# A change to a kernel

A Trainium2 kernel in Tile. Each change is traced through the code before it is run; then its result is given, and at the end why.

## The inputs

From the reference program:

~~~python
D_MODEL = 1024
BATCH = 1
SEQ = 1024
DEPTH = 1
DN_HEADS = 8
DN_HEAD_DIM = 128
DN_W = DN_HEADS * DN_HEAD_DIM
DN_CONV = 4
DN_CHUNK = 64
NSA_HEADS = 16
NSA_GROUPS = 4
NSA_REP = NSA_HEADS // NSA_GROUPS
NSA_HEAD_DIM = 64
NSA_W = NSA_HEADS * NSA_HEAD_DIM
NSA_KV_W = NSA_GROUPS * NSA_HEAD_DIM
CMP_LEN = 32
CMP_STRIDE = 16
CMP_HIDDEN = 2 * NSA_HEAD_DIM
SLC_LEN = 64
SLC_TOPK = 8
WINDOW = 256
ATT_QBLK = 128
SLC_QBLK = 64
D_FF = 4 * D_MODEL
IN_WIDTH = 4 * DN_W + 2 * DN_HEADS + NSA_W + 6 * NSA_KV_W + 3 * NSA_HEADS + 2 * D_MODEL
EPS = 1e-6
NEG = -1e30
FORCE = 1e9
kernel_name = "hybrid_gdn_nsa_parallel_block"
_drawn_inputs = setup_inputs
def setup_inputs(seed: int = 0) -> dict:
    key = jax.random.key(seed)
    ks = jax.random.split(key, 24)
    f32 = jnp.float32
    L = DEPTH
    def nrm(k, shape, scale):
        return jax.random.normal(k, shape, f32) * scale
    def gain(k, n):
        return 1.0 + 0.02 * jax.random.normal(k, (L, n), f32)
    dt = jnp.exp(jax.random.uniform(ks[4], (L, DN_HEADS), f32, math.log(1e-3), math.log(1e-1)))
    flat = CMP_LEN * NSA_HEAD_DIM
    return {
        "x": nrm(ks[0], (BATCH, SEQ, D_MODEL), 1.0),
        "norm_mix": gain(ks[1], D_MODEL),
        "w_in": nrm(ks[2], (L, D_MODEL, IN_WIDTH), D_MODEL ** -0.5),
        "dn_conv": nrm(ks[3], (L, DN_CONV, 3 * DN_W), DN_CONV ** -0.5),
        "dn_a_log": jnp.log(jax.random.uniform(ks[5], (L, DN_HEADS), f32, 1.0, 16.0)),
        "dn_dt_bias": dt + jnp.log(-jnp.expm1(-dt)),
        "dn_out_norm": gain(ks[6], DN_HEAD_DIM),
        "nsa_q_norm": gain(ks[7], NSA_HEAD_DIM),
        "nsa_k_norm_cmp": gain(ks[8], NSA_HEAD_DIM),
        "nsa_k_norm_slc": gain(ks[9], NSA_HEAD_DIM),
        "nsa_k_norm_win": gain(ks[10], NSA_HEAD_DIM),
        "cmp_pos_k": nrm(ks[11], (L, CMP_LEN, NSA_HEAD_DIM), 0.1),
        "cmp_w1_k": nrm(ks[12], (L, flat, CMP_HIDDEN), flat ** -0.5),
        "cmp_w2_k": nrm(ks[13], (L, CMP_HIDDEN, NSA_HEAD_DIM), CMP_HIDDEN ** -0.5),
        "cmp_pos_v": nrm(ks[14], (L, CMP_LEN, NSA_HEAD_DIM), 0.1),
        "cmp_w1_v": nrm(ks[15], (L, flat, CMP_HIDDEN), flat ** -0.5),
        "cmp_w2_v": nrm(ks[16], (L, CMP_HIDDEN, NSA_HEAD_DIM), CMP_HIDDEN ** -0.5),
        "w_proj_dn": nrm(ks[17], (L, DN_W, D_MODEL), DN_W ** -0.5),
        "w_proj_nsa": nrm(ks[18], (L, NSA_W, D_MODEL), NSA_W ** -0.5),
        "w_out": nrm(ks[19], (L, D_MODEL, D_MODEL), D_MODEL ** -0.5),
        "norm_mlp": gain(ks[20], D_MODEL),
        "w_up": nrm(ks[21], (L, D_MODEL, D_FF), D_MODEL ** -0.5),
        "w_down": nrm(ks[22], (L, D_FF, D_MODEL), D_FF ** -0.5),
    }
def setup_inputs(seed=0):
    import zlib
    import numpy as np
    out = dict(_drawn_inputs(seed))
    spreads = {}
    factors = {'norm_mix': 4.202,
     'dn_out_norm': 8.0,
     'nsa_q_norm': 8.0,
     'nsa_k_norm_cmp': 107.304,
     'nsa_k_norm_slc': 24.492,
     'nsa_k_norm_win': 25.612,
     'cmp_pos_k': 8.0,
     'cmp_pos_v': 26.704,
     'norm_mlp': 12.792}
    for name, (base, spread) in spreads.items():
        noise = np.random.default_rng([zlib.crc32(name.encode()), seed]).standard_normal(out[name].shape)
        drawn = base * np.exp(spread * noise) if base else spread * noise
        out[name] = __import__('jax').numpy.asarray(drawn.astype(out[name].dtype))
    for name, factor in factors.items():
        out[name] = (out[name] * factor).astype(out[name].dtype)
    return out
~~~

## The kernel

This version passes the check below. Parts that the changes do not touch are left out, as marked.

~~~python
from contextlib import ExitStack
from types import SimpleNamespace
import numpy as np
import concourse.bass as bass
import concourse.tile as tile
from concourse import mybir
from concourse._compat import with_exitstack
F32 = mybir.dt.float32
F32R = mybir.dt.float32r
BF16 = mybir.dt.bfloat16
AF = mybir.ActivationFunctionType
OP = mybir.AluOpType
AX = mybir.AxisListType
PSUM = bass.MemoryType.PSUM
DRAM = bass.MemoryType.DRAM
S = 1024
D = 1024
NT = 8
NDN = 8
NG = 4
NCMP = 63
DFF = 4096
EPS = 1e-6
BIG = 1e35
FLT_MIN = 1.17549435e-38
ASTR = 128 * 128 + 128
# ... lines 27 to 33 stand in the diff
    f = np.float32
    p = np.arange(128)[:, None]
    c = np.arange(128)[None, :]
    same = (p // CH) == (c // CH)
    ident = (p == c).astype(f)
    tri = (same & (p <= c)).astype(f)
    blk = same.astype(f)
    i, j = p % CH, np.arange(CH)[None, :]
    m1 = np.where(j < i, 0, 1e30).astype(f)
    m2 = np.where(i <= j, 0, -1e30).astype(f)
    l1 = ((i // 32 == j // 32) & (i // 16 != j // 16)).astype(f)
    l2 = (i // 32 != j // 32).astype(f) + 0 * m1
    d = p + 896 - np.arange(1024)[None, :]
    msel = np.where(d >= 0, 0, BIG).astype(f)
    d = p + 256 - np.arange(384)[None, :]
    mwin = np.where((d >= 0) & (d < 256), 0, BIG).astype(f)
# ... lines 50 to 58 stand in the diff
    hot = ((((p >= 80) & (p < 92)) | ((p >= 96) & (p < 112))) & (p % 4 == r)).astype(f)
    anyv = (pos[:, :, 0] >= 31).astype(f)
    j = np.arange(16)[None, None, :]
    bt = pos // 64
    forced = (j == 0) | (j == bt)
    okm = ((j <= bt) & ~forced).astype(f).reshape(128, 128)
    addm = np.where(forced, 1e9, np.where(j <= bt, 0.0, -1e30)).astype(f).reshape(128, 128)
    def far(pos):
        v = np.stack([-f(slope(h)) * (pos - 512).astype(f) for h in range(16)]).reshape(4, 4, -1)
        out = []
        for _ in range(3):
            hi = (v.view(np.uint32) & np.uint32(0xFFFFF000)).view(f)
            out.append(hi)
            v = v - hi
        return np.concatenate(out, 1)
    kx = np.zeros((4, 2, 64, 1024), f)
    kx[:, 0, 0:16] = np.where(np.arange(1024)[None] // 64 == np.arange(16)[:, None], 1e30, 0)
    kx[:, :, 16:28] = far(np.arange(1024))[:, None]
    kx[:, 0, 49:64:2] = kx[:, 0, 1:16:2]
    kx[:, 1, 48:64] = kx[:, 0, 0:16]
    for br in range(2):
        for hl in range(2):
            kx[:, br, 32 + 8 * hl + 4 * br:36 + 8 * hl + 4 * br] = -1.0
    kcc = np.zeros((4, 32, 256), f)
    kcc[:, 0:3] = far(np.arange(64) * 16 + 31).reshape(4, 3, 256)
# ... lines 84 to 90 stand in the diff
        for k in names:
            at[k] = (i, o, parts[k].shape[1])
            o += parts[k].shape[1]
        packs.append(np.ascontiguousarray(np.concatenate([parts[k] for k in names], axis=1)))
    return packs, at, kx, kcc
def prep(I):
    f = np.float32
    I = {k: np.asarray(v, dtype=f) for k, v in I.items()}
    con = np.ascontiguousarray
    def units(w, n):
        k, c = w.shape
        return con(w.reshape(k // 128, 128, n, c // n).transpose(2, 1, 0, 3))
    w = I["w_in"][0]
    dn = np.concatenate([w[:, s * 1024 + h * 128:s * 1024 + (h + 1) * 128] for h in range(8) for s in range(4)], 1)
    gt = w[:, 6720:8768]
    sm = np.concatenate([w[:, 4096:4112], w[:, 6672:6720]], 1)
    nb = np.concatenate([w[:, 5648:5904], w[:, 6160:6416], w[:, 5904:6160], w[:, 6416:6672], w[:, 4112:5136]], 1)
    nb = nb.reshape(4, 2, 128, 8, 256).transpose(3, 0, 2, 1, 4)
    pn = I["w_proj_nsa"][0].reshape(4, 2, 2, 64, 1024).transpose(0, 2, 1, 3, 4).reshape(1024, 1024)
    conv = I["dn_conv"][0].T.reshape(24, 128, 4).transpose(1, 0, 2).reshape(128, 96)
    twice = [np.concatenate([I[n][0], I[n][0]])[:, None] for n in ("nsa_q_norm", "nsa_k_norm_slc", "nsa_k_norm_win")]
    cst, _, kx, kcc = constants()
    cols = np.concatenate([I["norm_mix"][0].reshape(8, 128).T, I["norm_mlp"][0].reshape(8, 128).T,
                           I["dn_out_norm"][0][:, None]] + twice + [conv], 1)
    rows = np.concatenate([I["dn_a_log"][0], I["dn_dt_bias"][0], I["nsa_k_norm_cmp"][0]])[None]
    cw1, cpos = [], []
    for n in ("k", "v"):
        cw1.append(I["cmp_w1_" + n][0].reshape(4, 4, 128, 128).transpose(0, 2, 1, 3))
        cpos.append(I["cmp_pos_" + n][0].reshape(16, 128).T)
    cw1, cpos = np.stack(cw1), np.stack(cpos)
    cw2 = np.stack([I[n][0] for n in ("cmp_w2_k", "cmp_w2_v")])
    wd = I["w_down"][0].reshape(32, 128, 2, 512).transpose(0, 2, 1, 3)
    return dict(
        x=con(I["x"][0].T.reshape(8, 128, 1024)), w_dn=units(dn, 32), w_gt=units(gt, 16), w_sm=units(sm, 1)[0], w_cp=units(w[:, 5136:5648], 4), w_nb=con(nb),
        w_pd=units(I["w_proj_dn"][0], 8), w_pn=units(pn, 8), w_o=units(I["w_out"][0], 8), w_u=units(I["w_up"][0], 32),
        w_d=con(wd), cols=con(cols), rows=con(rows), cw1=con(cw1), cpos=con(cpos), cw2=con(cw2),
        cst0=cst[0], cst1=cst[1], cst2=cst[2], kx=kx, kcc=kcc)
@with_exitstack
def body(ctx: ExitStack, tc: tile.TileContext, A, out):
    nc = tc.nc
    V, SC, GP, PE, SY = nc.vector, nc.scalar, nc.gpsimd, nc.tensor, nc.sync
    _, AT, _, _ = constants()
    PL, stacks = SimpleNamespace(), {}
    def pool(n, bufs=1, side="left", **kw):
        stacks[n] = ExitStack()
        setattr(PL, n, stacks[n].enter_context(tc.tile_pool(name=n, bufs=bufs, side=side, **kw)))
    def bank(n, bufs):
        pool(n, bufs, space=PSUM)
    def shut(*names):
        for n in names:
            stacks.pop(n).close()
    cp = ctx.enter_context(tc.tile_pool(name="consts", bufs=1))
    wp = ctx.enter_context(tc.tile_pool(name="wp", bufs=1))
    pool("cq")
    dr = ctx.enter_context(tc.tile_pool(name="scratch", bufs=1, space=DRAM))
    def f(ap):
        return ap.bitcast(F32) if ap.dtype == F32R else ap
    def act(o, i, fn=AF.Copy, **kw):
        return SC.activation(o, i, fn, **kw)
    def mm(o, l, r, start, stop):
        return PE.matmul(o, l, r, start=start, stop=stop, skip_group_check=True)
    def dup(ap, n):
        p = ap.shape[0]
        return ap.rearrange("p (n d) -> p n d", n=n).unsqueeze(2).to_broadcast([p, n, 2, 64])
# ... lines 155 to 157 left out
    def gemm(ps, ks):
        n = len(ks)
        for i, (lh, ll, rh, rl) in enumerate(ks):
            mm(ps, lh, rh, i == 0, False)
            mm(ps, lh, rl, False, False)
            mm(ps, ll, rh, False, i == n - 1)
# ... lines 164 to 168 left out
    def K(n):
        i, o, w = AT[n]
        return cst[i][:, o:o + w]
# ... lines 172 to 183 left out
    for half in range(2):
        for k in range(8):
            xs.append(PL.pa.tile([128, 512], F32, name=f"x{half}{k}"))
# ... lines 187 to 192 left out
    ident = K("ident")
# ... lines 194 to 196 left out
    GP.memset(mhalf, -0.5)
    def rsqrt(o, ss, scale, eps):
        n = ss.shape[1]
        V.tensor_scalar(o, ss, scale, eps, op0=OP.mult, op1=OP.add)
        GP.tensor_tensor(o, o, mhalf[:ss.shape[0], :n], OP.pow)
    def root_rows(sa, ps, tag, sb, r4):
        p = ps.tile([128, 512], F32, name=tag)
        for i in range(4):
            mm(p[:, i:i + 1], sa[:, i * 128:(i + 1) * 128], K("ones")[:, 0:1], True, True)
        rsqrt(r4, p[:, 0:4], 1.0 / D, EPS)
        d = sb.tile([128, 4, 128], F32, name="rd", bufs=1)
        V.tensor_tensor(d, ident.unsqueeze(1).to_broadcast([128, 4, 128]),
                        r4.unsqueeze(2).to_broadcast([128, 4, 128]), OP.mult)
        p = ps.tile([128, 512], F32, name=tag)
        mm(p, K("ones"), flat(d), True, True)
# ... lines 212 to 229 left out
    def unit(src):
        ks = []
        for i in range(2):
            wr = wp.tile([128, 4, 128], F32, name="wr", bufs=3)
            SY.dma_start(wr, src[:, 4 * i:4 * i + 4])
            ks += parts(wr)
        return ks
    hh = PL.hp.tile([128, 8, S], F32R, name="hh")
    hl = PL.hp.tile([128, 8, S], F32R, name="hl")
    def proj(ps, ks, half):
        sl = slice(half * 512, (half + 1) * 512)
        gemm(ps, [(ks[k][0], ks[k][1], hh[:, k, sl], hl[:, k, sl]) for k in range(8)])
    HALF = [slice(0, 512), slice(512, 1024)]
# ... lines 243 to 247 left out
        return PL.ga.tile([128, w], F32, name="g")
# ... lines 249 to 251 left out
    def at(step, rank, fn, *args):
        due.append((step, rank, len(due), fn, args))
# ... lines 254 to 261 left out
    def x_sums(half):
        sa = [PL.pa.tile([128, 512], F32, name=f"sa{i}") for i in range(2)]
        for k in range(8):
# ... lines 265 to 269 left out
            (GP if half or k >= 4 else V).tensor_tensor(sa[k // 4], sa[k // 4], sq, OP.add)
# ... lines 271 to 278 left out
    def cp_out(u, half, ps):
        x = CX["x", u]
        for q, o in ((slice(0, 64), 0), (slice(64, 128), G1 - 1)):
# ... lines 282 to 308 left out
    gq = PL.cq.tile([128, 2, NT, NG, 8], F32, name="gq")
# ... lines 310 to 316 left out
    def gating():
        pb = PL.pb
        ext = PL.pt.tile([128, NT, 64], F32, name="tp")
        for t in range(NT):
            PE.transpose(ext[:, t, :], exT[:, t * 128:(t + 1) * 128], ident[:64, :64])
        act(gates, ext[:, :, 16:64], AF.Tanh, scale=0.5)
        V.tensor_scalar(gates, gates, 0.5, 0.5, op0=OP.mult, op1=OP.add)
        gv = gates.rearrange("p t (h c) -> p t h c", c=3)
        V.tensor_tensor(gv[:, :, :, 0], gv[:, :, :, 0], K("anyv").unsqueeze(2).to_broadcast([128, 8, 16]), OP.mult)
        for qb in range(4):
            sl = pb.tile([128, 4, 32], F32, name="sl", bufs=2)
            V.tensor_copy(sl, ident[:, 32 * qb:32 * qb + 32].unsqueeze(1).to_broadcast([128, 4, 32]))
            pg = PL.ps.tile([128, NT, 4, 4, 3], F32, name="s")
            mm(pg.rearrange("p t g r c -> p (t g r c)"), sl.rearrange("p a b -> p (a b)"),
               gates.rearrange("p t c -> p (t c)"), True, True)
            for hf in range(2):
                for br in range(2):
                    o = slice(64 * hf, 64 * hf + 64)
# ... lines 335 to 338 left out
        V.tensor_scalar(beta, th, 0.5, 0.5, op0=OP.mult, op1=OP.add)
        V.tensor_scalar(hbeta, th, 0.25, 0.25, op0=OP.mult, op1=OP.add)
        xa = pb.tile([128, 8, NT], F32, name="xa")
        V.tensor_tensor(xa, ext[:, :, 8:16].rearrange("p t h -> p h t"),
                        rows[:, 8:16].unsqueeze(2).to_broadcast([128, 8, NT]), OP.add)
# ... lines 344 to 350 left out
        V.tensor_scalar(s1, e, 2.0, None, op0=OP.add)
# ... lines 352 to 359 left out
        V.scalar_tensor_tensor(ln, ln, 1.0, s1, op0=OP.add, op1=OP.mult)
        V.tensor_scalar(ln, ln, 2.0, None, op0=OP.mult)
        V.scalar_tensor_tensor(ln, xa, 0.0, ln, op0=OP.max, op1=OP.add)
        V.tensor_tensor(ln, ln, na.unsqueeze(2).to_broadcast([128, 8, NT]), OP.mult)
        pg = PL.pc.tile([128, 64], F32, name="c")
        mm(pg, K("tri"), ln.rearrange("p h t -> p (h t)"), True, True)
        act(gc, pg.rearrange("p (h t) -> p h t", t=NT))
        pg = PL.pc.tile([128, 64], F32, name="c")
        mm(pg, K("blk"), ln.rearrange("p h t -> p (h t)"), True, True)
# ... lines 369 to 373 left out
        PE.transpose(pg, gc.rearrange("p h t -> p (h t)"), ident)
# ... lines 375 to 377 left out
    kcb = PL.cq.tile([128, NG, 128], F32, name="kcb")
    vcb = PL.cq.tile([128, NG, 128], F32, name="vcb")
# ... lines 380 to 384 left out
        ps = gtile()
# ... lines 386 to 393 left out
    def cmp_hidden(u, i):
# ... lines 395 to 400 left out
        for j in range(4):
            l = 8 * i + 2 * j
            mm(CX["h", u], w1[:, j, :], x.rearrange("p (g c) -> p g c", g=2)[:, :, l:l + 16 * (NCMP - 1) + 1:16],
               i == 0 and j == 0, i == 3 and j == 3)
        if u % 2 == 0:
# ... lines 406 to 409 left out
            V.tensor_tensor(t_ if i else p, w1,
                            CX["pos", v][:, 4 * i:4 * i + 4].unsqueeze(2).to_broadcast([128, 4, 128]), OP.mult)
            if i:
                V.tensor_tensor(p, p, t_, OP.add)
    def cmp_act(u):
        pb = PL.pb
        bp = PL.pc.tile([128, 1], F32, name="c")
        for j in range(4):
            mm(bp, CX["pb", u][:, j, :], K("ones")[:, 0:1], j == 0, j == 3)
# ... lines 419 to 432 left out
    def cmp_out(u):
        pb = PL.pb
        pc = PL.pc.tile([128, 4, 64], F32, name="c")
        for o in (0, 64) if u else (0,):
            for g in range(NG):
                mm(pc[o:o + NCMP, g, :], CX["b", u][:, g // 2, g % 2, :], CX["w2", u], True, True)
        if u == 1:
            GP.memset(vcb, 0.0)
# ... lines 441 to 451 left out
        V.tensor_tensor(kr[:NCMP], kr[:NCMP], rk[:NCMP].unsqueeze(2).to_broadcast([NCMP, 4, 64]), OP.mult)
        V.tensor_tensor(kr[:NCMP], kr[:NCMP], rows[:NCMP, 16:80].unsqueeze(1).to_broadcast([NCMP, 4, 64]), OP.mult)
        kcs = pb.tile([64, NG, 2, 64], F32, name="pt")
        GP.memset(kcs, 0.0)
        V.tensor_copy(kcs[:NCMP], dup(kr[:NCMP].rearrange("p a b -> p (a b)"), 4))
        CX["kcs"] = kcs
    def cmp_keys():
        pt = PL.pc.tile([128, 4, 64], F32, name="c")
        for g in range(NG):
            PE.transpose(pt[:, g, :], CX["kcs"][:, g].rearrange("p a b -> p (a b)"), ident[:64, :64])
        GP.memset(kcb, 0.0)
# ... lines 463 to 485 left out
    GP.memset(zer, 0.0)
# ... lines 487 to 494 left out
    def b3(ap, n=128):
        return ap.unsqueeze(2).to_broadcast([128, 4, n])
    def bm(n):
        return K(n).unsqueeze(1).to_broadcast([128, 4, 64])
    def t4(name, bufs, n=128):
        return pd.tile([128, 4, n], F32, name=name, bufs=bufs)
    def t2(name, bufs):
        return PL.p2.tile([128, 4, 128], F32, name=name, bufs=bufs)
    zs = [pd.tile([128, 4, 128], F32, name=f"zs{i}", bufs=1) for i in range(2)]
    for a in zs:
        GP.memset(a, 0.0)
    Q2 = [slice(0, 64), slice(64, 128)]
    def flip(src, pool="pt", name="tp"):
        pt = getattr(PL, pool).tile([128, 4, 128], F32, name=name)
        for i in range(4):
            PE.transpose(pt[:, i, :], src[:, i, :], ident)
        return pt
    def four(l, r):
        p = PL.ps.tile([128, 4, r.shape[2]], F32, name="s")
        for i in range(4):
            mm(p[:, i, :], l[:, i, :], r[:, i, :], True, True)
        return p
    def each(l, r):
        p = PL.ps.tile([128, 4, 64], F32, name="s")
        for i in range(4):
            for q in Q2:
                mm(p[q, i, :], l[q, i, :], r[q, i, :], True, True)
        return p
    def pairs(l, r):
        p = PL.ps.tile([128, 4, 64], F32, name="s")
        for i in range(4):
            for q in Q2:
                mm(p[q, i, :], l[:, i, q], r[:, i, q], True, True)
# ... lines 528 to 533 left out
    def move(ap, sl, t, load):
        for q in Q2:
            d = dense(ap, sl)[q, :, q]
            SY.dma_start(t[q] if load else d, d if load else t[q])
    def head(h, s0):
        H = {}
        a_, xz = asc[h % 2], xzs[h % 2]
        S4 = [slice(0, 4), slice(4, 8)]
# ... lines 542 to 578 left out
        def k_turn(half):
# ... lines 580 to 586 left out
            GP.tensor_tensor(kb, kn, b3(beg[:, h, sl]), OP.mult)
            H["kbe", half] = kb
            k2 = t4("ke", 3)
            GP.tensor_tensor(k2, kn, b3(ek[:, h, sl]), OP.mult)
            H["ke", half] = k2
            ut = t4("dm", 2, 64)
            for q in Q2:
# ... lines 594 to 600 left out
            GP.tensor_tensor(ut, ut, b3(beta[:, h, sl], 64), OP.mult)
            H["dm", half], H["qkt", half] = ut, dt
        def k_k(half):
# ... lines 604 to 607 left out
            GP.tensor_tensor(n1, dm, bm("l1"), OP.mult)
            n2 = t4("n2", 2, 64)
            GP.tensor_tensor(n2, dm, bm("l2"), OP.mult)
            H["n", half] = (n1, n2)
        def blocks():
# ... lines 613 to 615 left out
            X = xi[:, 0]
            V.tensor_copy(X, K("eye")[:64].rearrange("p (a b) -> p a b", a=16))
            tm = pd.tile([64, 16, 16], F32, name="xt", bufs=1)
            for j in range(15):
                n, m = 15 - j, j + 1
                V.tensor_tensor(tm[:, :n, :m], ab[:, j + 1:, j:j + 1].to_broadcast([64, n, m]),
                                X[:, j:j + 1, :m].to_broadcast([64, n, m]), OP.mult)
# ... lines 623 to 635 left out
        def q_sums(half):
# ... lines 637 to 639 left out
            for i in range(4):
                for q, o in (Q2, Q2[::-1]):
                    mm(ps[o, i:i + 1], sq[:, i, q], K("ones")[:, 0:1], True, True)
# ... lines 643 to 646 left out
        def k_q(half):
# ... lines 648 to 651 left out
            GP.tensor_tensor(w[:, :, 64:192], ac, H["gcB"].rearrange("p (t c) -> p t c", c=128)[:, S4[half]],
# ... lines 653 to 671 left out
        def inv_x(level, half):
# ... lines 673 to 678 left out
            else:
                for q in Q2:
                    V.tensor_tensor(zs[half][q, :, q], z[q], p[q], OP.subtract)
        def u_w(half):
# ... lines 683 to 685 left out
            for i in range(4):
                for q in Q2:
                    mm(p[q, i, :], z[q, i, q], vb[q, i, :], True, True)
# ... lines 689 to 694 left out
        def chunk(c):
            half, i, q = c // 8, (c % 8) // 2, c % 2
            P_ = slice(64 * q, 64 * q + 64)
            Q_ = slice(64 - 64 * q, 128 - 64 * q)
# ... lines 699 to 703 left out
            if St is None:
                V.tensor_copy(vn[P_], u[P_, i, :])
            else:
                mm(ps, H["wq", half][:, i, q * 128:(q + 1) * 128], St, True, False)
                V.tensor_tensor(vn[P_], u[P_, i, :], ps[P_], OP.subtract)
            if c < 15:
                p2 = PL.pc.tile([128, 128], F32, name="c")
                mm(p2, H["ke", half][P_, i, :], vn[P_], True, True)
                H["S"] = Sn = PL.p2.tile([128, 128], F32, name="St", bufs=2)
                if St is None:
# ... lines 714 to 716 left out
            mm(ps[Q_], H["qkt", half][P_, i, :], vn[P_], St is None, True)
            act(o[Q_, i, :], ps[Q_], AF.Copy, scale=H["rq", half][Q_, i:i + 1])
        def out_norm(half):
# ... lines 720 to 725 left out
            GP.tensor_tensor(o, o, b3(ss), OP.mult)
        def out_turn(half):
            pt = flip(H["o", half], "pc", "c")
            of = t2("of", 1)
            for q in range(2):
                a, b = slice(64 * q, 64 * q + 64), slice(64 - 64 * q, 128 - 64 * q)
# ... lines 732 to 735 left out
        for i, s in enumerate((1, 0, 2, 3)):
# ... lines 737 to 774 left out
    def fill_nb(u):
        w, X = [], {}
        def prep():
            for kp in range(4):
# ... lines 779 to 783 left out
                w.append((wh, wl))
        def go(t):
            tk = slice(t * 128, (t + 1) * 128)
            ps = gtile(256)
            gemm(ps, [(hh[:, k, tk], hl[:, k, tk], w[k // 2][0][:, k % 2], w[k // 2][1][:, k % 2])
                      for k in range(8)])
            x = PL.p2.tile([128, 256], F32, name="nx", bufs=4)
            act(x, ps, AF.Copy, scale=col_r[:, t:t + 1])
            if u in (2, 3):
                SY.dma_start(nvd[u - 2, tk, :], x)
                return
            sq = flat(t4("tmp", 1))[:, 0:256]
            act(sq, x, AF.Square)
            ss = PL.p2.tile([128, 4], F32, name="fss", bufs=2)
            V.tensor_reduce(ss, sq.rearrange("p (a b) -> p a b", a=4), axis=AX.X, op=OP.add)
            rsqrt(ss, ss, 1.0 / 64, EPS)
            x4 = x.rearrange("p (a b) -> p a b", a=4)
            V.tensor_tensor(x4, x4, ss.unsqueeze(2).to_broadcast([128, 4, 64]), OP.mult)
            X[t] = x
        def turn(t):
            tk = slice(t * 128, (t + 1) * 128)
            x = X.pop(t)
            pt = PL.pt.tile([128, 2, 128], F32, name="tp")
            for i in range(2):
                PE.transpose(pt[:, i, :], x[:, i * 128:(i + 1) * 128], ident)
            o = PL.p2.tile([128, 2, 128], F32, name="fo", bufs=2)
            if u < 2:
                act(o, pt, AF.Copy, scale=cols[:, 18 + u:19 + u])
            else:
                act(o, pt, AF.Copy, scale=qcol)
            d = 4 + 2 * u if u < 2 else 2 * u
            SY.dma_start(nsd[d:d + 2, :, tk].rearrange("a p t -> p a t"), o)
        def plan(s, j):
            for t in (2 * j, 2 * j + 1):
                at(s, 1, go, t)
                if u not in (2, 3):
                    at(s + 2, -0.5 + 0.1 * (t % 2), turn, t)
        return prep, [lambda s, j=j: plan(s, j) for j in range(4)]
    nbs = [fill_nb(u) for u in range(8)]
    gts = [fill_rows(A["w_gt"][u], gtd[u]) for u in range(16)]
    s = 10
    for h in range(NDN):
        head(h, s)
        last = s
        s += 8
        fills = gts if h == 7 else nbs[6:] if h == 6 else [nbs[h], gts.pop(0)]
        for prep_, go_ in fills:
            at(s - 2, 2, prep_)
            for go in go_:
                go(s)
                s += 1
    END, FULL = last + 24, last + 28
    def tail_b():
        shut("pb")
        pool("pf", side="right")
        pool("p2", side="right")
    def tail_c():
        shut("pc", "ps", "pt", "gb", "pd", "p2")
        del PL.gb
        for n, b in (("S", 2), ("T", 2), ("m", 2), ("o", 1)):
            bank("p" + n, b)
        pool("pn")
    def tail_d():
        shut("pf", "hp")
        pool("pr", side="right")
# ... lines 849 to 857 stand in the diff
        mcmp = K("mcmp").rearrange("p (t c) -> p t c", t=8)
        okm = K("okm").rearrange("p (t c) -> p t c", t=8)
# ... lines 860 to 869 stand in the diff
        V.tensor_copy(far, raw)
        QC = [[pn.tile([128, 4, 128], F32R, name=f"qc{i}{j}") for j in range(4)] for i in range(2)]
        for t in range(8):
            a = QC[t // 4][t % 4]
            V.tensor_copy(a[64:96], hot[64:96])
            V.tensor_copy(a[96:128].rearrange("p r (h c) -> p r h c", h=2), K("edge")[96:128, 2 * t:2 * t + 2]
                          .unsqueeze(1).unsqueeze(3).to_broadcast([32, 4, 2, 64]))
        nsp = [pn.tile([128, 80], F32, name=f"nsp{i}") for i in range(2)]
        for a in nsp:
            GP.memset(a, 0.0)
        mts = [pn.tile([128, 112], F32R, name=f"mts{i}") for i in range(2)]
        for a in mts:
            V.tensor_copy(a, nsp[0][:, 0:1].to_broadcast([128, 112]))
        O = PL.po.tile([128, 2, 256], F32, name="o")
    def keys(g):
        p = PL.pr if g % 2 else PL.pn
        ks = p.tile([128, 2, S], F32R, name="ks")
        kd = p.tile([128, 2, S], F32R, name="kd")
        vv = p.tile([128, NT, 2, 64], F32, name="vv")
        kk[g] = ks, kd, vv
        keys_half(g, 0)
    def keys_half(g, c):
        ks, kd, _ = kk[g]
        sl = slice(c * 512, (c + 1) * 512)
        src = nsd[4 + g // 2:8:2, 64 * (g % 2):64 * (g % 2) + 64, sl].rearrange("b p t -> p b t")
        ra, rb = [PL.pn.tile([128, 2, 512], F32, name=n) for n in ("ra", "rb")]
        SY.dma_start(ra[0:64], src)
        SY.dma_start(ra[64:128], A["kx"][g, :, :, sl].rearrange("b p t -> p b t"))
        SY.dma_start(rb[0:64], src)
        SY.dma_start(rb[64:128], src)
        act(ks[:, :, sl], ra)
        act(kd[:, :, sl], rb)
        V.tensor_tensor(kd[0:64, :, sl], rb[0:64], f(kd[0:64, :, sl]), OP.subtract)
    def values_of(g):
        for br in range(2):
            SY.dma_start(kk[g][2][:, :, br, :],
                         nvd[br, :, 64 * g:64 * g + 64].rearrange("(t p) c -> p t c", p=128))
    def queries(g, t):
        raw = PL.pn.tile([128, 4, 128], F32, name="qraw", bufs=3)
        src = nsd[8 + 2 * g:10 + 2 * g, :, t * 128:(t + 1) * 128].rearrange("a (r d) t -> d (a r) t", r=2)
        SY.dma_start(raw[0:64], src)
        SY.dma_start(raw[64:128], src)
        return raw
    def g2(ap):
        return ap.rearrange("p a b -> p (a b)")
    def at3(when, fn, *args):
        if when < 0:
            when = max(1.6 * when, 1e-3 * when - 4.9)
        at(FULL + 1 + when, 0.5, fn, *args)
    kk = {}
    def item(i, g, t):
        X = {}
        adds = V if i == 31 else GP
        gt = gates[:, t, 12 * g:12 * g + 12].rearrange("p (r c) -> p r c", c=3)
        spans = []
        for br in range(2):
            t0 = 0 if br == 0 else max(0, t - 2)
            spans.append((t0, t + 1 - t0))
        def load():
            if t == 0:
                keys(g)
            X["qr"] = queries(g, t)
            X["qn"] = qn = PL.pn.tile([128, 2, 128], F32, name="qn", bufs=2)
            SY.dma_start(qn, nsd[8 + 2 * g:10 + 2 * g, :, t * 128:(t + 1) * 128].rearrange("a p t -> p a t"))
        def parts():
            qr = X["qr"]
            X["qd"] = qd = PL.pn.tile([128, 4, 128], F32R, name="qd", bufs=5)
            act(qd, qr)
            act(qc()[0:64], qr[0:64])
            V.tensor_tensor(qd[64:128], qr[64:128], f(qd[64:128]), OP.subtract)
        def qc():
# ... lines 941 to 948 stand in the diff
            mx = PL.pn.tile([128, 4], F32, name="cmx", bufs=2)
            sm = PL.pn.tile([128, 4], F32, name="csm", bufs=2)
            for r in range(4):
                o = 2 * (r % 2) + r // 2
                V.tensor_tensor_reduce(pc[:, o, :], psc[:, r, :], mcmp[:, t, :], 1.0, 3e38,
                                       OP.add, OP.min, mx[:, o:o + 1])
            for r in range(4):
                act(pc[:, r, :], pc[:, r, :], AF.Exp, scale=-1.0, bias=mx[:, r:r + 1], accum_out=sm[:, r:r + 1])
            X["pc"], X["sm"] = pc, sm
        def cmp_choose():
            pc, sm = X["pc"], X["sm"]
            rc = PL.pn.tile([128, 4], F32, name="rc", bufs=2)
            V.reciprocal(rc, sm)
            if t >= 4:
                pp = PL.pn.tile([128, 4, 64], F32, name="pp", bufs=2)
                V.scalar_tensor_tensor(pp, pc, FLT_MIN, pc, op0=OP.is_ge, op1=OP.mult)
                V.tensor_tensor(pp, pp, rc.unsqueeze(2).to_broadcast([128, 4, 64]), OP.mult)
                V.scalar_tensor_tensor(pp, pp, FLT_MIN, pp, op0=OP.is_ge, op1=OP.mult)
                pr = PL.pn.tile([128, 16, 4], F32, name="pr", bufs=2)
                V.tensor_reduce(pr.rearrange("p a b -> p (a b)"), pp.rearrange("p r c -> p c r"), axis=AX.X, op=OP.add)
                im = PL.pn.tile([128, 16], F32, name="im", bufs=2)
                V.tensor_reduce(im, pr[:, :, 0:3], axis=AX.X, op=OP.add)
                V.scalar_tensor_tensor(im, pr[:, :, 3], 0.5, im, op0=OP.mult, op1=OP.add)
                V.scalar_tensor_tensor(im[:, 1:16], pr[:, 0:15, 3], 0.5, im[:, 1:16], op0=OP.mult, op1=OP.add)
                V.tensor_tensor(im, im, okm[:, t, :], OP.mult)
                V.tensor_tensor(im, im, addm[:, t, :], OP.add)
                m8 = PL.pn.tile([128, 8], F32, name="m8", bufs=2)
                V.max(m8, im)
                V.match_replace(im, m8, im, -3e38)
                V.tensor_scalar(nsp[t % 2][:, 64:80], im, -2e38, None, op0=OP.is_gt)
            V.tensor_tensor(rc.rearrange("p (b a) -> p b a", b=2), rc.rearrange("p (b a) -> p b a", b=2),
                            gt.rearrange("p (a b) c -> p b a c", a=2)[:, :, :, 0], OP.mult)
            V.tensor_tensor(pc, pc, rc.unsqueeze(2).to_broadcast([128, 4, 64]), OP.mult)
        def choice():
            X["ch"] = p = PL.pm.tile([80, 128], F32, name="m")
            PE.transpose(p, nsp[t % 2], ident)
        def choice_rows():
            p = X["ch"]
            act(qc()[64:80], p[64:80].unsqueeze(1).to_broadcast([16, 4, 128]))
        def cmp_turn():
            p = PL.pm.tile([128, 2, 128], F32, name="m")
            for b in range(2):
                PE.transpose(p[:, b, :], g2(X["pc"][:, 2 * b:2 * b + 2, :]), ident)
            X["pT"] = p
        def cmp_part():
            p = X["pT"]
            X["pT"] = pT = PL.pn.tile([128, 2, 128], F32, name="PT", bufs=2)
            act(pT, p)
        def cmp_values():
            pT = X["pT"]
            p = PL.pm.tile([128, 256], F32, name="m")
            for b in range(2):
                mm(p[:, b * 128:(b + 1) * 128], vcb[:, g, :], pT[:, b, :], True, True)
            X["acc"] = p
        def cmp_out():
            p = X["acc"]
            X["acc"] = acc = PL.pn.tile([128, 256], F32, name="acc", bufs=4)
            act(acc, p)
        def peak(br, r, a, b):
            t0, n = spans[br]
            w = b - a
            if "mx" not in X:
                X["mx"] = PL.pn.tile([128, 2, 4], F32, name="mx", bufs=2)
                if t >= 4:
                    X["mx2"] = PL.pn.tile([128, 4], F32, name="mx2", bufs=2)
            ps = PL.pS.tile([128, 512], F32, name="S")
            mm(ps[:, :w], qc()[0:96, r, :], kk[g][0][0:96, br, t0 * 128 + a:t0 * 128 + b], True, True)
            mask = msel[:, 128 * (7 - t):] if br == 0 else mwin[:, 128 * (3 - n):]
            junk = PL.pn.tile([128, 512], F32, name="junk", bufs=2)
            o = X["mx2"][:, r:r + 1] if a else X["mx"][:, br, r:r + 1]
            V.tensor_tensor_reduce(junk[:, :w], ps[:, :w], mask[:, a:b], 1.0, 3e38, OP.add, OP.min, o)
        def peaks():
            mx = X["mx"]
            if t >= 4:
                V.tensor_tensor(mx[:, 0], mx[:, 0], X["mx2"], OP.min)
            mt = mts[i % 2]
            V.tensor_copy(mt[:, 96:104], g2(mx))
            V.tensor_tensor(mt[:, 104:112], g2(mx), f(mt[:, 96:104]), OP.subtract)
        def peak_rows():
            X["pk"] = p = PL.pm.tile([112, 128], F32, name="m")
            PE.transpose(p, f(mts[i % 2]), ident)
        def peak_set():
            p = X["pk"]
            for r in range(4):
                act(qc()[96:112, r, :], p[96:112], AF.Copy, scale=hot[96:112, r, 0:1])
        def weights(br, k):
            ks, kd, vv = kk[g]
# ... lines 1036 to 1048 stand in the diff
            elif ("sum", br) in X:
                adds.tensor_tensor(X["sum", br], X["sum", br], P, OP.add)
            elif ("one", br) in X:
                X["sum", br] = s = PL.pr.tile([128, 4, 128], F32, name=f"sum{br}", bufs=2 - br)
                adds.tensor_tensor(s, X.pop(("one", br)), P, OP.add)
            else:
                X["one", br] = P
        def values(br, k, first, last):
            vv = kk[g][2]
            P = X.pop((br, k))
            for hf in range(2):
                mm(O[hf * 64:hf * 64 + 64, br], vv[:, k, br, :], g2(P[:, 2 * hf:2 * hf + 2, :]), first, last)
        def total(br):
            X["tot", br] = p = PL.pm.tile([128, 2, 128], F32, name="m")
            for hf in range(2):
                mm(p[hf * 64:hf * 64 + 64], ones[:, 0:64], g2(X["sum", br][:, 2 * hf:2 * hf + 2, :]), True, True)
        def share(br):
            b = PL.pr.tile([128, 256], F32, name="bs", bufs=3)
            V.transpose(b, g2(X["tot", br]))
            c = PL.pr.tile([128, 8], F32, name="coef", bufs=4)
            V.reciprocal(c, b[:, 0::32])
            V.tensor_tensor(c, c, gq[:, br, t, g], OP.mult)
            X["bs", br] = b = PL.pr.tile([128, 256], F32, name="bs", bufs=3)
            V.transpose(b, c.unsqueeze(2).to_broadcast([128, 8, 32]))
        def join(br):
            b = X["bs", br]
            V.tensor_tensor(b, O[:, br], b, OP.mult)
            acc = X["acc"]
            GP.tensor_tensor(acc, acc, b, OP.add)
            if br == 1:
                SY.dma_start(ond[2 * g:2 * g + 2, :, t * 128:(t + 1) * 128].rearrange("a p q -> p a q"),
                             acc.rearrange("p (a q) -> p a q", a=2))
        at3(i - 5, load)
        if t == 0:
            at3(i - 2.3, values_of, g)
            at3(i - 1.5, keys_half, g, 1)
        at3(i - 3.2, parts)
        at3(i - 2.75, cmp_scores)
        at3(i - 2.5, cmp_choose)
        at3(i - 2.2, cmp_turn)
        at3(i - 2.1, cmp_part)
        at3(i - 1.95, cmp_values)
        at3(i - 1.85, cmp_out)
        if t >= 4:
            at3(i - 1.7, choice)
            at3(i - 1.6, choice_rows)
        pk = []
        for br in range(2):
            n = spans[br][1]
            cut = [0, n] if n <= 4 else [0, (n + 1) // 2, n]
            pk += [(br, r, a * 128, b * 128) for a, b in zip(cut, cut[1:]) for r in range(4)]
        for j, args in enumerate(pk):
            at3(i - 1.47 + 1.0 * j / len(pk), peak, *args)
        at3(i - 0.42, peaks)
        at3(i - 0.3, peak_rows)
        at3(i - 0.2, peak_set)
        tiles = [(0, k) for k in [t] + list(range(t))]
        tiles += [(1, k) for k in [t, t - 2, t - 1] if k >= 0]
        n = len(tiles)
        lag = min(0.3, 2.5 / n)
        for j, (br, k) in enumerate(tiles):
# ... lines 1110 to 1121 stand in the diff
        for k in range(0, 8, 2):
            raw = PL.pn.tile([128, 2, 512], F32, name="ra" if k % 4 else "rb")
            SY.dma_start(raw, odd[k:k + 2, :, half * 512:half * 512 + 512].rearrange("a p t -> p a t"))
            split(raw, oh[:, k:k + 2], ol[:, k:k + 2])
    def dn_weights(half, c):
        D_["w", half, c] = unit(A["w_pd"][c])
    def dn_part(half, c, j):
        oh, ol = D_["o", half]
        ks = D_["w", half, c]
        if j == 0:
            D_["y"] = PL.ga.tile([128, 512], F32, name="g")
        for k in (2 * j, 2 * j + 1):
            mm(D_["y"], ks[k][0], oh[:, k], k == 0, False)
            mm(D_["y"], ks[k][0], ol[:, k], False, False)
            mm(D_["y"], ks[k][1], oh[:, k], False, k == 7)
    def dn_gate(half, c):
        sl = slice(half * 512, half * 512 + 512)
        th = PL.pr.tile([128, 512], F32, name="th", bufs=1)
        SY.dma_start(th, gtd[c, :, sl])
        V.scalar_tensor_tensor(th, th, 1.0, D_["y"], op0=OP.add, op1=OP.mult)
        SY.dma_start(mxd[c, :, sl], th)
    seq = [(g, t) for g in range(NG) for t in range(8)]
    for half in range(2):
        at3(0.2 + 16 * half, dn_rows, half)
        for c in range(8):
            e = 1.5 + 2 * (8 * half + c)
            if half and c >= 6:
                e = 22 + 2 * c
            at3(e - 0.5, dn_weights, half, c)
            for j in range(4):
                at3(e + j / 2, dn_part, half, c, j)
            at3(e + 1.8, dn_gate, half, c)
# ... lines 1154 to 1159 stand in the diff
    pool("pw", 4)
    pool("py", 4)
    shut("po", "pm", "pT", "pS", "ga", "pr")
    pool("pf", 4, side="right")
    bank("pq", 4)
    def big(right):
        return (PL.pf if right else PL.pe).tile([128, 8, 512], F32R, name="big")
    def t512(p, name, bufs=None):
        return p.tile([128, 512], F32, name=name, **({} if bufs is None else dict(bufs=bufs)))
    rows_o, mixes, ks = [], [], {}
    for half in range(2):
        rows_o.append([PL.py.tile([128, 8, 512], F32R, name="o") for _ in range(2)])
        mixes.append([big(True) for _ in range(2)])
    def ns_rows(half):
        for k in range(8):
            raw = t512(PL.pw, "a11")
            SY.dma_start(raw, ond[k, :, HALF[half]])
            split(raw, rows_o[half][0][:, k], rows_o[half][1][:, k])
    def ns_merge(c, half):
        if c not in ks:
            ks[c] = unit(A["w_pn"][c])
        oh, ol = rows_o[half]
        mh, ml = mixes[half]
        th, md = t512(PL.pw, "a12"), t512(PL.pw, "a21")
        SY.dma_start(th, gtd[8 + c, :, HALF[half]])
        SY.dma_start(md, mxd[c, :, HALF[half]])
        py = t512(PL.pq, "V")
        gemm(py, [(*ks[c][k], oh[:, k], ol[:, k]) for k in range(8)])
        V.scalar_tensor_tensor(th, th, 1.0, py, op0=OP.add, op1=OP.mult)
        GP.tensor_tensor(md, md, th, OP.add)
        act(mh[:, c], md, AF.Copy, scale=0.5)
        V.scalar_tensor_tensor(ml[:, c], md, 0.5, f(mh[:, c]), op0=OP.mult, op1=OP.subtract)
    ns_rows(0)
    for c, half in [(0, 0), (1, 0), (0, 1), (1, 1)] + [(c, half) for c in range(2, 8) for half in range(2)]:
        if (c, half) == (1, 0):
            ns_rows(1)
        ns_merge(c, half)
    shut("py")
    pool("pe", 3)
    pool("p5")
    x1, sums = [[], []], [None, None]
    CB = 3
    def out_proj(half, c):
        mh, ml = mixes[half]
        if half == 0 or c >= CB:
            ks[c] = unit(A["w_o"][c])
        x = t512(PL.p5, "c", 8) if half else t512(PL.pw, "a12" if c < 4 else "a21")
        x1[half].append(x)
        SY.dma_start(x, A["x"][c, :, HALF[half]])
        ps = t512(PL.pq, "V")
        gemm(ps, [(*ks[c][k], mh[:, k], ml[:, k]) for k in range(8)])
        V.tensor_tensor(x, x, ps, OP.add)
        SY.dma_start(x1d[c, :, HALF[half]], x)
        if c == 0:
            sums[half] = t512(PL.p5, "sa", 2)
            act(sums[half], x, AF.Square)
        else:
            sq = t512(PL.pw, "tmp", 2)
            act(sq, x, AF.Square)
            (V if half else GP).tensor_tensor(sums[half], sums[half], sq, OP.add)
    def root(half):
        return root_rows(sums[half], PL.pq, "Q", PL.p5, PL.p5.tile([128, 4], F32, name="r4", bufs=1))
    def sub(o, a, b, eng=None):
        (eng or GP).tensor_tensor(o, a, b, OP.subtract)
# ... lines 1224 to 1233 left out
    def norm_second(r):
# ... lines 1235 to 1237 left out
        def head(j):
            b12.append(t512(PL.p5, "b", 4))
            V.scalar_tensor_tensor(b12[j], x1[1][j], cols[:, 8 + j:9 + j], r, op0=OP.mult, op1=OP.mult)
            sub(raw[:, j], b12[j], raw[:, j], V)
            b22.append(t512(PL.p5, "c", 8))
            V.scalar_tensor_tensor(b22[j], x1[1][4 + j], cols[:, 12 + j:13 + j], r, op0=OP.mult, op1=OP.mult)
        def second(j):
            t.append(t512(PL.p5, "c", 8))
# ... lines 1246 to 1264 left out
        for j in range(4):
            parts_of("B22", b22[j], j, GP)
        yield
    def weights_of(blocks, p):
# ... lines 1269 to 1275 left out
        if p == 5:
            GP.tensor_tensor(a21, a21, a22, OP.add)
# ... lines 1278 to 1303 left out
    def up_mm(n, p):
# ... lines 1305 to 1312 left out
        for k in range(4):
            ck = slice(k * 128, (k + 1) * 128)
            first, last = k == 0 and p in (1, 2, 4, 5), k == 3
            mm(ps, wh[:, ck], b[:, k], first, False)
            mm(ps, wh[:, ck], b[:, 4 + k], False, False)
            mm(ps, wl[:, ck], b[:, k], False, last)
# ... lines 1319 to 1321 left out
        elif p == 2:
# ... lines 1323 to 1325 left out
        elif p == 4:
# ... lines 1327 to 1338 left out
    order.append((NP - 1, 3))
# ... lines 1340 to 1344 left out
    dorder.append((NC - 1, 3))
# ... lines 1346 to 1384 left out
    def down_mm(n, i, p):
# ... lines 1386 to 1390 left out
        for j in range(4):
            ps = DP[n, key][j]
            cj = slice(j * 128, (j + 1) * 128)
            mm(ps, wh[:, cj], ah, fresh and i == 0, False)
            mm(ps, wh[:, cj], al, False, False)
            mm(ps, wl[:, cj], ah, False, i == J - 1)
# ... lines 1397 to 1412 left out
    def run_up(q):
        nonlocal ready
# ... lines 1415 to 1460 left out
~~~

## The check

Each version is built for the chip and then run in the instruction-level simulator with its race detector on. The run must end, and the outputs must be finite and agree with the reference within bounds. A version can fail by a data race, a semaphore race, a deadlock, NaN or inf, wrong values, a read of memory that it has not written, or a refusal by the build. The simulator fills memory that was never written with NaN and refuses most reads of bytes that still belong to an earlier tile. Tile gives a tile its slot at its first write; tiles of one tag take their slots in the order in which the code first writes them, while other ready work may be reordered; a deadlock over slots is found when the kernel is built. The race detector takes semaphore waits and drains, with what follows from them, as order. Queue order serves between TensorE's matmuls and transposes, except in the row-tile case below; on another engine it does not order a compute instruction's write after an earlier compute instruction's read, whatever the distance. It also counts as data races, when nothing orders them, two engines on one PSUM bank and 32-partition quadrant, reads included; two matmuls from different row tiles of one tiling mode into one bank and quadrant; and two Pool instructions in which different Q7 cores both read or both write the same 16 partitions, the cores being counted from each operand's start partition. A wait on an engine's compute instruction covers its earlier compute instructions. Most reads of SBUF or PSUM bytes last written under another tensor's name are refused, padding included.

## Change 1, to the kernel above

~~~diff
--- before.py
+++ after.py
@@ -27,7 +27,7 @@
 CH = 64
 WB = 5
 CONST = (("ident", "tri", "blk", "ones", "anyv"), ("m1", "m2", "l1", "l2", "eye"),
-         ("msel", "mwin", "mcmp", "okm", "addm", "hot", "capd", "capw", "edge"))
+         ("msel", "mwin", "mcmp", "okm", "addm", "hot", "gsel", "edge"))
 def slope(h):
     return float(np.float32(2.0 ** (-8.0 * (h + 1) / 16)))
 def constants():
@@ -50,9 +50,7 @@
     pos = np.arange(8)[None, :, None] * 128 + p[:, :, None]
     cc = np.arange(64)[None, None, :]
     mcmp = np.where((pos >= cc * 16 + 31) & (cc < NCMP), 0, BIG).astype(f).reshape(128, 512)
-    c64 = np.arange(64)[None, :]
-    capd = np.where(p % 64 <= c64, 0, 1e30).astype(f)
-    capw = np.where(p % 64 > c64, 0, 1e30).astype(f)
+    gsel = ((p // 32 == np.arange(4)[None, :]) & (p % 32 < 3)).astype(f)
     th = np.arange(16)[None, :]
     edge = np.where(th % 2, p - 112 == 2 * (th // 2 - 2), p - 112 == th + 1).astype(f)
     r = np.arange(512)[None, :] // 128
@@ -84,7 +82,7 @@
     kcc = kcc.reshape(128, 256)
     eye = np.broadcast_to(np.eye(16, dtype=f).reshape(1, 256), (128, 256))
     parts = dict(ident=ident, tri=tri, blk=blk, ones=np.ones((128, 128), f), m1=m1, m2=m2, l1=l1, l2=l2, msel=msel,
-                 mwin=mwin, mcmp=mcmp, hot=hot, capd=capd, capw=capw, edge=edge, anyv=anyv, okm=okm, addm=addm, eye=eye)
+                 mwin=mwin, mcmp=mcmp, hot=hot, gsel=gsel, edge=edge, anyv=anyv, okm=okm, addm=addm, eye=eye)
     packs, at = [], {}
     for i, names in enumerate(CONST):
         o = 0
@@ -849,9 +847,9 @@
     at(14, -9, tail_b)
     at(END, -9, tail_c)
     at(FULL + 0.95, -9, tail_d)
-    msel = mwin = mcmp = okm = addm = hot = ones = identb = capd = capw = onesr = far = QC = nsp = mts = O = None
+    msel = mwin = mcmp = okm = addm = hot = ones = gsel = far = QC = nsp = mts = O = None
     def sparse_setup():
-        nonlocal msel, mwin, mcmp, okm, addm, hot, ones, identb, capd, capw, onesr, far, QC, nsp, mts, O
+        nonlocal msel, mwin, mcmp, okm, addm, hot, ones, gsel, far, QC, nsp, mts, O
         pn = PL.pn
         load_consts(pn, 2)
         msel, mwin = K("msel"), K("mwin")
@@ -860,10 +858,8 @@
         addm = K("addm").rearrange("p (t c) -> p t c", t=8)
         hot = K("hot").rearrange("p (r q) -> p r q", r=4)
         ones = K("ones")
-        onesr = pn.tile([128, 128], F32R, name="onesr")
-        identb, capd, capw = [pn.tile([128, w], BF16, name=f"cb{i}") for i, w in enumerate((128, 64, 64))]
-        for o, n in ((identb, "ident"), (capd, "capd"), (capw, "capw"), (onesr, "ones")):
-            V.tensor_copy(o, K(n))
+        gsel = pn.tile([128, NG, 128], F32R, name="gsel")
+        V.tensor_copy(gsel, K("gsel").unsqueeze(2).to_broadcast([128, NG, 128]))
         raw = pn.tile([128, 256], F32, name="junk", bufs=2)
         SY.dma_start(raw, A["kcc"])
         far = pn.tile([128, 256], F32R, name="far")
@@ -941,8 +937,7 @@
             return QC[t // 4][t % 4]
         def cmp_scores():
             psc = PL.pm.tile([128, 4, 64], F32, name="m")
-            o = slice(32 * g, 32 * g + 3)
-            mm(g2(psc), onesr[o], far[o], True, False)
+            mm(g2(psc), gsel[:, g, :], far, True, False)
             for a in range(2):
                 mm(g2(psc[:, 2 * a:2 * a + 2, :]), X["qn"][:, a, :], kcb[:, g, :], False, True)
             pc = PL.pn.tile([128, 4, 64], F32, name="pc", bufs=4)
@@ -1036,13 +1031,13 @@
             kt = slice(k * 128, (k + 1) * 128)
             ps = PL.pT.tile([128, 4, 128], F32, name="T")
             mm(g2(ps), kd[:, br, kt], g2(X["qd"]), True, False)
-            cap = capd if k == t else capw if br == 1 and k == t - 2 else None
-            mm(g2(ps), ks[:, br, kt], g2(qc()), False, cap is None)
-            if cap is not None:
-                for q in Q2:
-                    mm(ps[q, :, q], identb[q, q], cap[q].unsqueeze(1).to_broadcast([64, 4, 64]), False, True)
-            P = PL.pr.tile([128, 4, 128], F32, name="P", bufs=5)
+            mm(g2(ps), ks[:, br, kt], g2(qc()), False, True)
+            P = PL.pr.tile([128, 4, 128], F32, name="P", bufs=6)
             act(P, ps, AF.Exp, scale=-1.0)
+            if k == t:
+                GP.affine_select(P, P, [[0, 4], [1, 128]], OP.is_ge, 0.0, base=0, channel_multiplier=-1)
+            elif br == 1 and k == t - 2:
+                GP.affine_select(P, P, [[0, 4], [-1, 128]], OP.is_ge, 0.0, base=-1, channel_multiplier=1)
             X[br, k] = P
             if spans[br][1] == 1:
                 X["sum", br] = P
@@ -1110,12 +1105,19 @@
             at3(i + j / n, weights, br, k)
             first = j == 0 or tiles[j - 1][0] != br
             last = j == n - 1 or tiles[j + 1][0] != br
-            at3(i + j / n + lag, values, br, k, first, last)
+            j0 = j - (0 if br == 0 else t + 1)
+            e = i + (j + (j0 % 2 == 0 and not last)) / n + lag
+            times.append(e)
+            at3(e, values, br, k, first, last)
             if last:
-                e = i + j / n + lag
-                at3(e + 0.07, total, br)
-                at3(e + 0.15, share, br)
-                at3(e + 0.25, join, br)
+                ends.append((e + 0.07, total, share, join, br))
+    times, ends = [], []
+    def finish_items():
+        for e, total, share, join, br in ends:
+            e = min([x for x in times if x >= e], default=e) + 1e-6
+            at3(e, total, br)
+            at3(e + 0.08, share, br)
+            at3(e + 0.18, join, br)
     D_ = {}
     def dn_rows(half):
         D_["o", half] = oh, ol = [PL.pr.tile([128, 8, 512], F32R, name=n) for n in ("oh", "ol")]
@@ -1154,6 +1156,7 @@
     at(END, -8, sparse_setup)
     for i, (g, t) in enumerate(seq):
         item(i, g, t)
+    finish_items()
     for e in sorted(due, key=lambda e: e[:3]):
         e[3](*e[4])
     shut("pn", "cq")
~~~

### Trace

1. Hunks in order.
   - The `CONST` pack 2 drops `capd` and `capw` and gains `gsel` (4 columns).
   - `constants()` builds `gsel[p, g]` = 1 where p // 32 == g and p % 32 < 3, and `parts` follows.
   - The `nonlocal` list drops `identb`, `capd`, `capw` and `onesr`.
   - `sparse_setup` replaces those four tiles by `gsel` [128, 4, 128] F32R in `pn`.
   - `cmp_scores` uses `gsel[:, g, :]` against all 128 rows of `far`, in PSUM tag "m".
   - `weights` drops the cap matmuls into tag "T". `P` goes from 5 to 6 slots, and `GP.affine_select` runs after `Exp`.
   - `values` times shift in pairs, and `total`, `share` and `join` move to `finish_items`.

2. Does `gsel` select the right rows? `kcc` is (4, 32, 256) with rows 0:3 filled, reshaped to 128 rows, so group g holds rows 32g to 32g+2. For g = 2, `gsel[:, 2, :]` is 1 on partitions 64 to 66 only. The K=128 product sums the three far pieces, as `onesr[o]`, `far[o]` did. `far` is written in full by `V.tensor_copy(far, raw)` and `gsel` by its own `tensor_copy`, both in `sparse_setup` at `END`. The value is unchanged.

3. PSUM flags in `psc`: one start over 256 columns, then two 128-column F32 matmuls without start. They add where bits are set, over the same 128 partitions. All now use full rows, so no row tiles mix.

4. Do the select predicates match the caps? For k == t: base 0, multiplier −1, pattern +1 on the query, so key p is kept where c − p ≥ 0. `capd` had 0 where p % 64 <= c64. For k == t−2: −1 + p − c ≥ 0, i.e. p > c, matching `capw`. The off-diagonal 64-blocks the selects also zero were already masked by the `edge` rows against the 1e30 rows of `kx`: th even masks block th+1, th odd masks block 2(t−2). Finite results agree.

5. The select is on Pool, SBUF to SBUF, in place at start partition 0, so each Q7 core keeps its own 16 partitions. It stands between `act(P, ...)` and the readers `adds` and `values`, and Tile orders it by the tile's accesses.

6. What does `Exp` see now on masked entries? Formerly ps got +1e30 before `act(P, ps, AF.Exp, scale=-1.0)`, giving 0. Now, inside a diagonal 64×64 block, ps holds only max − score. The max comes from `peak`, where `msel` or `mwin` adds BIG to future keys before the min, so future keys are not bounded by it.

7. How large can the excess be? `nsa_q_norm` is scaled by 8 and `nsa_k_norm_slc` by 24.492 on RMS-normalised 64-vectors. The norms are about 8·8 = 64 and 8·24.5 = 196. The product is 12,544·cos. With the usual 1/8 (the line for `qcol` is left out) it is 1,568·cos, and cos spreads about 1/8, so scores spread about 196. `nsa_k_norm_win` at 25.612 is like it. Two scores differ by a spread of about 277.

8. First trip, t = 0, query 0: the only allowed key is 0, and keys 1 to 63 of the same block are uncapped. An excess over 88.7 overflows fp32 exp, and roughly a third of such pairs exceed it. So the first `P` already holds +inf in many places, for every head, and every diagonal tile repeats it for early rows of a block. The lower edge of the window has the same exposure.

9. Does the select close it? It replaces rather than multiplies, so 0.0 stands where inf stood and the outputs should stay finite. It does not prevent ScalarE from writing inf into `P`; that is inf on the way. The previous order of mask and exp kept it finite.

10. `values` order. An even j0 that is not last uses (j+1)/n, equal to its odd successor's time; insertion order keeps j0 = 0, with start, first. br 0's last at t = 7 is i + 7/11 + 0.227 = 0.863, and br 1's first is 1.045. They share the `O` bank, and br 0 is complete before br 1's start clears bits.

11. Can `join` read `O` after the next item's start? t = 7 br 0: 0.863 + 0.07 = 0.933 rounds up to 1.045, join at 1.225; the next item's br 0 write is at 1.3. t = 7 br 1: 1.206 rounds to 1.3, join 1.48, next br 1 write 1.8. t = 3 br 0: join 1.194, next 1.425. t = 0 br 1: total 1.55, join 1.73, next 2.05. The last item's br 1 takes the default. The order holds.

12. Slots. `sum1` has one: for t = 6, total at 1.318, next first write at 1 + 9/11 = 1.818. `P` is alive at most about 3.5 tiles by the delayed values; at t = 0 it doubles as the sum until 1.55, with five P tiles written by then, within 6. `acc` lives from −1.85 to at most 1.73, and its fourth successor is written at 2.15. `tot` in tag "m" spans 0.08, and no two further "m" tiles open inside that span.

13. Space: `P` adds 2,048 bytes per partition. `pn` loses 512 (`onesr`), 512 (`cb`) and about 496 of constants, and gains 2,048. The total cannot be formed from the printed lines; growth is near 2.5 KiB.

14. Weighing: the races, PSUM groups, order and values close. The one certain new event is +inf written by `AF.Exp` into `P` at the first diagonal tile, before the select. It comes first on every schedule, provided the run objects to inf on the way. If only outputs count, the select's fill of 0.0 would carry the version through. The forecast is a failure by inf.

Verdict before the run: it produces NaN or inf (chance of passing: 36 in 100).

### Result

The version produced NaN or inf.

~~~text
NonfiniteError: dt.float32@T_11827_set:[[512, 128], [1, 512]]_acted has 434 nonfinite elements, 0.6622314453125%
~~~

## Trying a fix

Step 8 found it: the name `_acted` and the shape 128 by 512 fit `P` after `AF.Exp`, and 434 of 65,536 elements is the printed 0.66 percent. Masked scores need a bound before `Exp`; `affine_select` comes too late, on both masked tile kinds.

~~~diff
--- before.py
+++ after.py
@@ -1034,5 +1034,8 @@
             mm(g2(ps), ks[:, br, kt], g2(qc()), False, True)
             P = PL.pr.tile([128, 4, 128], F32, name="P", bufs=6)
-            act(P, ps, AF.Exp, scale=-1.0)
+            capped = k == t or (br == 1 and k == t - 2)
+            if capped:
+                V.tensor_scalar(P, ps, -80.0, None, op0=OP.max)
+            act(P, P if capped else ps, AF.Exp, scale=-1.0)
             if k == t:
                 GP.affine_select(P, P, [[0, 4], [1, 128]], OP.is_ge, 0.0, base=0, channel_multiplier=-1)
~~~

`Exp` now sees at most 80 on masked tiles, about 5.5e34, which is finite; the select then writes 0.0 there. Allowed keys sit near or above zero in `ps`, far from the clamp, so weights keep their values. No tile is added; `P` is first written by VectorE in the same code order. The risk is a fault in the select or the shifted `values` and `join` that the first error hid. Chance of passing: 80 in 100.

The patched version passed the check.

The run shows that bounding `Exp` on both masked kinds is enough; it does not show whether each kind needed the bound, and the version was not run on a chip. The patch cures the overflow at its source and keeps the select, with no order beyond what the clamp needs. On masked tiles `Exp` now waits for the VectorE pass. The forecast's "`P` is first written by VectorE" is true of those tiles; ScalarE still writes the others first.

## Why change 1 failed

The deciding rule comes from the message, read with the code: an inf in an activation's result fails the check, even where a later instruction overwrites it. Before the change, the `identb` by `capd` or `capw` products put 1e30 on the masked entries of the diagonal quarters of `ps`, so `Exp` gave 0 there. By the code the select replaces values, so a chip would likely have finite outputs and likely only the checker objects; this was not run.

The trace in hindsight. The forecast was right, at the first nonfinite activation. Steps 6 to 9 decided it, and the result settles the doubt in step 14. Step 7 rested on the left-out line for `qcol` and on an assumed 1/8 spread of cosines. Step 8's "roughly a third" is for query 0 alone, and the count neither confirms nor refutes it, since the message does not say which tile. The patched version keeps the `values` times, `finish_items`, `gsel`, the selects and six `P` slots and passes, so none of these raised a fault in the simulator, and the tiles fit, which step 13 could not total.

To carry over. When a mask moves from before an exponential to after it, check whether the subtracted maximum covers the masked entries too; if not, the exponential itself can overflow, and this check rejects the inf even though a later select overwrites it.
